# A change to a kernel

A Trainium2 kernel in raw Bass. Each change is traced through the code before it is run; then its result is given, and at the end why.

## The inputs

From the reference program:

~~~python
D_MODEL = 1024
BATCH = 1
SEQ = 2048
DEPTH = 2
DEC_BATCH = 1
DEC_SEQ = 32
PAST_LEN = 1024
CHUNK = 64
N_HEADS = 16
HEAD_DIM = 64
N_KV_HEADS = 4
GQA_GROUP = N_HEADS // N_KV_HEADS
ATTN_WIDTH = N_HEADS * HEAD_DIM
KV_WIDTH = N_KV_HEADS * HEAD_DIM
WINDOW = 128
WINDOW_CHUNKS = WINDOW // CHUNK
POOL_WIDTH = D_MODEL
POOL_WINDOWS = (2, 4, 8, 16)
N_POOL_GROUPS = len(POOL_WINDOWS)
POOL_GROUP_WIDTH = POOL_WIDTH // N_POOL_GROUPS
POOL_HIST = max(POOL_WINDOWS) - 1
N_POOL_LAYERS = (DEPTH + 1) // 2
N_ATTN_LAYERS = DEPTH // 2
NORM_EPS = 1e-6
MASK_VALUE = -1e30
kernel_name = "chunk_streaming_pool_swa_hybrid_step"
_drawn_inputs = setup_inputs
def setup_inputs(seed: int = 0) -> dict:
    key = jax.random.key(seed)
    ks = jax.random.split(key, 18)
    nrm = jax.random.normal
    f32 = jnp.float32
    return {
        "x_prompt": nrm(ks[0], (BATCH, SEQ, D_MODEL), f32),
        "x_sample": nrm(ks[1], (DEC_BATCH, DEC_SEQ, D_MODEL), f32),
        "c_prompt": nrm(ks[2], (BATCH, D_MODEL), f32),
        "c_sample": nrm(ks[3], (DEC_BATCH, D_MODEL), f32),
        "cache_pool": nrm(ks[4], (N_POOL_LAYERS, DEC_BATCH, POOL_HIST, POOL_WIDTH), f32),
        "cache_k": nrm(ks[5], (N_ATTN_LAYERS, DEC_BATCH, min(WINDOW, PAST_LEN), N_KV_HEADS, HEAD_DIM), f32),
        "cache_v": nrm(ks[6], (N_ATTN_LAYERS, DEC_BATCH, min(WINDOW, PAST_LEN), N_KV_HEADS, HEAD_DIM), f32),
        "norm_g": 1.0 + 0.1 * nrm(ks[7], (DEPTH, D_MODEL), f32),
        "ada_w": 0.5 * D_MODEL ** -0.5 * nrm(ks[8], (DEPTH, D_MODEL, 3 * D_MODEL), f32),
        "ada_b": 0.02 * nrm(ks[9], (DEPTH, 3 * D_MODEL), f32),
        "pool_w_in": D_MODEL ** -0.5 * nrm(ks[10], (N_POOL_LAYERS, D_MODEL, 2 * POOL_WIDTH), f32),
        "pool_w_grp": POOL_GROUP_WIDTH ** -0.5 * nrm(ks[11], (N_POOL_LAYERS, N_POOL_GROUPS, POOL_GROUP_WIDTH, POOL_GROUP_WIDTH), f32),
        "pool_scale": 1.0 + 0.1 * nrm(ks[12], (N_POOL_LAYERS, POOL_WIDTH), f32),
        "pool_w_out": POOL_WIDTH ** -0.5 * nrm(ks[13], (N_POOL_LAYERS, POOL_WIDTH, D_MODEL), f32),
        "attn_w_in": D_MODEL ** -0.5 * nrm(ks[14], (N_ATTN_LAYERS, D_MODEL, 2 * ATTN_WIDTH + 2 * KV_WIDTH), f32),
        "attn_sinks": nrm(ks[15], (N_ATTN_LAYERS, N_HEADS), f32),
        "attn_w_out": ATTN_WIDTH ** -0.5 * nrm(ks[16], (N_ATTN_LAYERS, ATTN_WIDTH, D_MODEL), f32),
        "final_g": 1.0 + 0.1 * nrm(ks[17], (D_MODEL,), f32),
    }
def setup_inputs(seed=0):
    import zlib
    import numpy as np
    out = dict(_drawn_inputs(seed))
    spreads = {}
    factors = {'cache_pool': 2.731, 'pool_scale': 3.215, 'attn_sinks': 8.0}
    for name, (base, spread) in spreads.items():
        noise = np.random.default_rng([zlib.crc32(name.encode()), seed]).standard_normal(out[name].shape)
        drawn = base * np.exp(spread * noise) if base else spread * noise
        out[name] = __import__('jax').numpy.asarray(drawn.astype(out[name].dtype))
    for name, factor in factors.items():
        out[name] = (out[name] * factor).astype(out[name].dtype)
    return out
~~~

## The kernel

This version passes the check below. Parts that the changes do not touch are left out, as marked.

~~~python
from contextlib import ExitStack
import concourse.bass as bass
from concourse import mybir
F32 = mybir.dt.float32
F32R = mybir.dt.float32r
I32 = mybir.dt.int32
ALU = mybir.AluOpType
ACT = mybir.ActivationFunctionType
AX_X = mybir.AxisListType.X
P = 128
D_MODEL = 1024
KT = D_MODEL // P
SEQ = 2048
PART = 512
PARTS = SEQ // PART
SAMPLE = 32
COLS = PART + SAMPLE
TILES = PART // P
GROUPS = 4
WINDOWS = (2, 4, 8, 16)
HIST = 16
HEADS = 16
HEAD_DIM = 64
WINDOW = 128
EPS = 1e-6
BIG = 1e33
RING = 4
AHEAD = 2
LANDING = 8
CHUNKS = 3
FORE = 2
EARLY = 24
SHIFT = 2
LOWEST = -3e38
U_PROMPT = 2 * HIST
U_SAMPLE = U_PROMPT + PART + 2 * HIST
U_COLS = U_SAMPLE + SAMPLE
S_COLS = HIST + PART + HIST + SAMPLE
K_CACHE = WINDOW + PART
K_NEW = K_CACHE + WINDOW
K_COLS = K_NEW + SAMPLE
OPENING_BANK = 4
R_ADA_B, R_NORM, R_FINAL, R_POOL, R_C, R_ALL = 0, 48, 64, 72, 80, 96
def slope(h):
    return 2.0 ** (-8.0 * (h + 1) / HEADS)
def spans(c0, w):
    out = []
    if c0 < PART:
        out.append((c0, min(w, PART - c0), 0))
    if c0 + w > PART:
        s = max(c0, PART)
        out.append((s, c0 + w - s, 1))
    return out
class Schedule:
    def __init__(self):
# ... lines 56 to 76 left out
        self.slot, self.before, held, at = [], [], {}, 0
# ... lines 78 to 90 left out
        for st in steps:
# ... lines 92 to 95 left out
        for u in self.units:
            for kind in (u["kind"],
                         "anygate" if u["kind"] in ("gate", "agate") else None,
                         "added" if u["kind"] in ("u", "gate") else None, "kept" if u["kind"] in ("u", "gate", "kv") else None):
                if kind:
                    u["nth_" + kind] = seen.get(kind, 0) + 1
                    seen[kind] = seen.get(kind, 0) + 1
    def split_to(self, j):
        while self.splits <= j:
            self.steps.append(("W", self.splits))
            self.splits += 1
    def tile(self, name):
        self.tiles.append(name)
        return len(self.tiles) - 1
    def group(self, p, j, kind, **more):
        return [self.unit(p, j, kind, b, **more) for b in range(len(self.blocks(p)))]
# ... lines 112 to 125 left out
        self.units.append(dict(u=u, s=self.stage, p=p, j=j, kind=kind, b=b, c0=c0, w=w, bank=bank, prev=self.last_in.get(bank), **more))
# ... lines 127 to 130 left out
    def project(self, u, k_from=0, k_to=KT, split=None):
        self.steps.append(("U", u, k_from, k_to))
        if k_to == KT and self.units[u]["b"] == 0:
            self.split_to((self.units[u]["j"] if split is None else split) + AHEAD)
    def ada(self, count=1):
        for _ in range(count):
            i = self.ada_next
            self.ada_next += 1
            self.steps.append(("ADA", i))
            if i % KT == KT - 1 and i < self.summed:
                self.steps.append(("MR", i // KT))
    def early(self, p, n):
        if p:
            i = EARLY // 3 * (p - 1) + n
            self.steps.append(("FW", i))
    def early_out(self, p, n):
        if p:
            self.steps.append(("FS", EARLY // 3 * (p - 1) + n))
    def early_next(self, p, n):
        i = EARLY // 3 * (p - 1) + n + FORE
        if p and i < EARLY:
            self.steps.append(("FL", i))
    def extra_banks(self, p):
        return (3,) if p else (3, 4)
    def blocks(self, p):
        return [(0, COLS // 2), (COLS // 2, COLS // 2)] if p == 0 else [(0, PART)]
    def out_rows(self, p):
        return ([TILES] if p == 0 else []) + list(range(TILES))
    def pool(self, p):
        s = self.steps
        n_tok = TILES + (p == 0)
        opened = []
        if p == 0:
            for i in range(KT):
                s.append(("FILL", 0 if i == 0 else 1 if i % 2 == 0 and i > 2 else 2, "o"))
                self.ada(1)
            self.split_to(0)
            s.extend([("FILL", 5, "o"), ("MT", 0)])
            for t in range(n_tok):
                s.extend([("FILL", 2 if t else 0, "o"), ("XT", 0, t)])
                if t < 2:
                    s.append(("XS", 0, t))
            s.extend([("HF", k) for k in range(KT)])
            s.append(("FILL", 10, "o"))
            self.split_to(1)
            s.extend([("XS", 0, t) for t in range(2, n_tok)])
            s.append(("NA", 0, 0))
            s.extend([("HS", 0, k) for k in range(KT)])
            tiles = [self.tile(("pin", i)) for i in range(2)]
            late = [self.unit(0, tiles[i], "u", 1, n=i, g=0, i=i) for i in range(2)]
            for i in range(2):
                s.append(("U", late[i], 0, KT))
                self.ada(KT // 2)
            s.extend([("NB", 0), ("MT", 1), ("SH", 0), ("FILL", 3, "s")])
            opened = [[self.unit(0, tiles[i], "u", 0, n=i, g=0, i=i)] for i in range(2)]
        def emit(us):
            for u in us:
                self.project(u)
                if opened and u == opened[0][0]:
                    s.append(("HC",))
                    s.extend([("E1", x) for x in late])
                if p and self.units[u]["n"] == 0:
                    s.append(("NA", p - 1, 1))
                s.append(("E1", u))
        def mixed(g, late):
            lower = []
            j = self.tile(("grp", g))
            for m in range(2):
                for u in self.group(p, j, "z", n=2 * g + m, g=g, m=m):
                    self.project(u)
                    s.extend(late + lower)
                    lower = [("E2", late[0][1])] if late and late[0][0] == "E1" else []
                    late = [("E1", u)]
            s.extend(late + lower + [("E2", late[0][1])])
# ... lines 205 to 207 left out
        for g in range(GROUPS):
            if g == 0:
                held = p == 0
            for i in range(2):
                emit(opened[i] if g == 0 and opened else self.group(p, self.tile(("pin", 2 * g + i)), "u", n=2 * g + i, g=g, i=i))
# ... lines 213 to 227 left out
            for i in range(2):
                us = self.group(p, self.tile(("pin", KT + 2 * g + i)), "gate", n=KT + 2 * g + i, g=g, i=i)
# ... lines 230 to 283 left out
    def next_attention(self, p):
        heads = [("HS", PARTS + p, k) for k in range(KT)]
        return [[("XA", p)]], {3: [("DG", p)], 4: [("NB", PARTS + p)] + heads[:2], 5: heads[2:5], 6: heads[5:]}
    def out_units(self, name, layer, p, plan, behind):
        s = self.steps
        order, made = [], []
        def finish(u, k_from=0):
            self.project(u, k_from)
            s.append(("E1", u))
            if layer == 0 and self.units[u]["b"] == len(self.blocks(p)) - 1:
                if made:
                    s.append(("XM", p, made[-1]))
                made.append(self.units[u]["n"])
        top = 3 + len(self.extra_banks(p)) if layer else 3
        for n in range(KT if (layer, p) != (1, PARTS - 1) else KT - 2):
            j = self.tile((name, n))
# ... lines 300 to 323 left out
    def last_pair(self, p):
        s = self.steps
        pair = [self.tile(("aout", n)) for n in (KT - 2, KT - 1)]
        made = []
        for half in range(2):
# ... lines 329 to 341 left out
        s.extend([(kind, p, t) for kind in ("FT", "FO") for t in (2, 3)])
    def attention(self, p):
# ... lines 344 to 351 left out
        def item(g, hp, tiles):
            a = len(self.items)
            self.items.append(dict(a=a, p=p, g=g, hp=hp, tiles=tiles, sample=tiles == (4,)))
            return a
# ... lines 356 to 388 left out
        for g in range(GROUPS):
            n = 2 * KT + 5 * g
            for what, tile, kind, ks, more in (
# ... lines 392 to 398 left out
                us = self.group(p, self.tile(tile), kind, **more)
# ... lines 400 to 425 left out
def trunk_kernel(nc, I, O):
    sched = Schedule()
    tiles, units, items, steps = sched.tiles, sched.units, sched.items, sched.steps
    with ExitStack() as ctx:
        def sb(name, shape, dt=F32):
            return ctx.enter_context(nc.sbuf_tensor(name, shape, dt))
        def ps(name, shape):
            return ctx.enter_context(nc.psum_tensor(name, shape, F32))
        def sem(name):
            return ctx.enter_context(nc.semaphore(name))
        x_even, x_odd = sb("x_even", [P, KT, COLS]), sb("x_odd", [P, KT, PART])
        h_all_hi = sb("h_all_hi", [P, KT, SHIFT + COLS], F32R)
        with nc.sbuf_tensor("h_full", [P, KT, SHIFT + COLS], F32) as h_full:
            pass
        h_all_lo = sb("h_all_lo", [P, KT, SHIFT + COLS], F32R)
        with nc.sbuf_tensor("opening", [P, LANDING, 1024], F32) as opening:
# ... lines 442 to 444 left out
        with nc.sbuf_tensor("w_raw", [P, RING, KT * P], F32) as w_raw:
# ... lines 446 to 448 left out
        with nc.sbuf_tensor("diag_halves", [P, 10, P], F32R) as diag_halves:
# ... lines 450 to 452 left out
        with nc.sbuf_tensor("chunks", [P, CHUNKS, 1024], F32) as chunks:
            with nc.sbuf_tensor("fore_raw", [P, FORE, 1024], F32) as fore_raw, nc.sbuf_tensor("fore_hi", [P, FORE, 1024], F32R) as fore_hi:
                with nc.sbuf_tensor("mod_second", [P, 1024], F32) as mod_second:
                    pass
        pt_hi, pt_lo = sb("pt_hi", [P, 1024], F32R), sb("pt_lo", [P, 1024], F32R)
        k_hi, k_lo = sb("k_hi", [P, 2, K_COLS], F32R), sb("k_lo", [P, 2, K_COLS], F32R)
        v_st = sb("v_st", [P, 2, TILES + 3, P], F32R)
        kv_t = sb("kv_t", [P, WINDOW + COLS])
        kv_keep = sb("kv_keep", [P, GROUPS, WINDOW])
        silu_g = sb("silu_g", [P, 2, COLS])
        rstd_b = sb("rstd_b", [P, COLS])
        acc = sb("acc", [P, COLS])
        sq = sb("sq", [P, COLS])
        bias = sb("bias", [P, 4, 2 * WINDOW])
        dist = sb("dist", [P, 2 * WINDOW])
        kv_cache = sb("kv_cache", [P, GROUPS, P])
        u_keep, u_last = sb("u_keep", [P, KT, HIST]), sb("u_last", [P, KT, HIST])
        u_cache = sb("u_cache", [P, KT, HIST])
        nat = sb("nat", [P, P])
        ident, ones = sb("ident", [P, P]), sb("ones", [P, P])
        ones_r, rstd_parts = sb("ones_r", [P, P], F32R), sb("rstd_parts", [P, 10], F32R)
        prm_rows, prm = sb("prm_rows", [P, P]), sb("prm", [P, R_ALL])
        c_t, c_s = sb("c_t", [P, 16]), sb("c_s", [P, 16])
# ... lines 476 to 478 left out
        gain = sb("gain", [P, 2, KT, 2])
# ... lines 480 to 494 left out
        h_hi, h_lo, h_raw = h_all_hi[:, :, SHIFT:], h_all_lo[:, :, SHIFT:], h_full[:, :, SHIFT:]
# ... lines 496 to 505 left out
        ps_s, ps_t, ps_o = ps("ps_s", [P, 2, 512]), ps("ps_t", [P, 2, 512]), ps("ps_o", [P, 512])
# ... lines 507 to 520 left out
        w_kept = [sem(f"w_kept{i}") for i in range(RING)]
        w_fetched = [sem(f"w_fetched{i}") for i in range(RING + 1)]
        w_hi_ready, w_lo_ready, ada_done, ada_added = sem("w_hi_ready"), sem("w_lo_ready"), sem("ada_done"), sem("ada_added")
        prm_turned, prm_ready, c_tanh, c_ready, mod_ready = (
            sem("prm_turned"), sem("prm_ready"), sem("c_tanh"), sem("c_ready"), sem("mod_ready"))
        x_first, x_loaded = [sem(f"x_first{t}") for t in range(TILES + 1)], [sem("x_loaded0"), sem("x_loaded1")]
        x_turned, x_put_act, x_put_dve, x_squared = sem("x_turned"), sem("x_put_act"), sem("x_put_dve"), sem("x_squared")
        h_hi_ready, h_lo_ready, h_raw_ready = sem("h_hi_ready"), sem("h_lo_ready"), sem("h_raw_ready")
        h_first_hi, h_first_lo = sem("h_first_hi"), sem("h_first_lo")
        ssum_done, var_ready, rstd_ready, diag_ready, rstd_spread, rb_ready = (
            sem("ssum_done"), sem("var_ready"), sem("rstd_ready"), sem("diag_ready"), sem("rstd_spread"), sem("rb_ready"))
        unit_done, scaled, biased, tanh_ready, gate_ready = (
            sem("unit_done"), sem("scaled"), sem("biased"), sem("tanh_ready"), sem("gate_ready"))
        pooled_ready, pooled_hi, pooled_lo = sem("pooled_ready"), sem("pooled_hi"), sem("pooled_lo")
        y_ready, yz_hi, yz_lo = sem("y_ready"), sem("yz_hi"), sem("yz_lo")
        x_new, sq_ready, acc_ready, x_scaled = sem("x_new"), sem("sq_ready"), sem("acc_ready"), sem("x_scaled")
        q_hi_ready, q_lo_ready = sem("q_hi_ready"), sem("q_lo_ready")
        k_prev, k_hi_half, k_lo_half, k_hi_ready, k_lo_ready = (
            sem("k_prev"), sem("k_hi_half"), sem("k_lo_half"), sem("k_hi_ready"), sem("k_lo_ready"))
# ... lines 540 to 556 left out
        w_hi_dram = nc.dram_tensor("w_hi_kept", (len(kept), P, KT * P), F32, kind="Internal").ap()
        w_lo_dram = nc.dram_tensor("w_lo_kept", (len(kept), P, KT * P), F32, kind="Internal").ap()
        mod_dram = nc.dram_tensor("mod_dram", (6, 2, 2, D_MODEL), F32, kind="Internal").ap()
        x_mid = nc.dram_tensor("x_mid", (PARTS, P, KT, COLS), F32, kind="Internal").ap()
        def own(j):
            return home[j] == j and j not in fore
        def splits(j):
            return sum(1 for i in kept if i <= j and own(i))
        def keeps(j):
            return sum(1 for i in kept if i <= j and slot_of[i] == slot_of[j] and own(i))
        def fore_done(eng):
            for i in range(FORE):
                eng.wait_ge(fore_kept[i], 32 * sum(1 for n in range(EARLY) if n % FORE == i))
            eng.wait_ge(mod_summed, len(sched.mods) - 3)
        def stores(m):
            return 64 * (m - 1)
        def fetches(j):
            return sum(1 for i in range(j + 1) if slot_of[i] == slot_of[j] and not own(i))
        def tile_used(eng, j):
            eng.wait_ge(unit_done, sched.last_unit[j] + 1)
        first, summed_from = sched.first, sched.summed
        mod_at = {m: i + 1 for i, m in enumerate(sched.mods)}
        def ada_slot(i):
            return (i % LANDING, i // LANDING + 1) if i < first else (LANDING + (i - first) % CHUNKS, (i - first) // CHUNKS + 1)
# ... lines 581 to 584 left out
        def bank_of(u):
            return whole_bank(u)[:, shifts(u):512]
        def whole_bank(u):
            return ps_u[u["bank"]] if u["bank"] < 3 else ps_s[:, u["bank"] - 3, :]
        def shifts(u):
            return SHIFT if u["p"] == 0 and u["b"] == 0 and u["kind"] in ("u", "gate") else 0
        loads, per_slot = [], [0] * (RING + 1)
        for j, t in enumerate(tiles):
            if own(j):
                per_slot[slot_of[j]] += 32 if t[0] == "kv" else 16
            loads.append(per_slot[slot_of[j]])
        width = [2 * 2 * P if t[0] == "grp" else KT * P for t in tiles]
        def x_of(p):
            return x_odd if p % 2 else x_even
        def x_halves(p, t):
            if p:
                return ("act", "dve")
            return ("act", "act") if t % 2 == 0 else ("dve", "dve")
        xt = [s for s in steps if s[0] == "XT"]
        xt_at = {s[1:]: n for n, s in enumerate(xt)}
        xt_act = {s[1:]: sum(1 for r in xt[:n + 1] if "act" in x_halves(*r[1:])) for n, s in enumerate(xt)}
        xt_dve = {s[1:]: sum(1 for r in xt[:n + 1] if "dve" in x_halves(*r[1:])) for n, s in enumerate(xt)}
        ft = [s for s in steps if s[0] == "FT"]
        ft_at = {s[1:]: n for n, s in enumerate(ft)}
        ft_nth = {s[1:]: sched.out_rows(s[1]).index(s[2]) for s in ft}
        ft_act = {s[1:]: sum(1 for r in ft[:n + 1] if ft_nth[r[1:]] % 2 == 0) for n, s in enumerate(ft)}
        ft_dve = {s[1:]: sum(1 for r in ft[:n + 1] if ft_nth[r[1:]] % 2 == 1) for n, s in enumerate(ft)}
        def ft_bank(p, t):
            return "s" if ft_nth[(p, t)] == 0 or (p, t) == (PARTS - 1, 3) else "t"
        def ft_from(p, t):
            if p < PARTS - 1:
                return 0
            return KT - 1 if t >= 2 else KT - 2
        def scaled_at(p, t, k):
            return p * KT + k + (2 if p == PARTS - 1 and t >= 2 and k > KT - 2 else 0)
        def norm_span(p, r):
            if p < PARTS - 1 or r < 2:
                return 0, TILES + (p == 0)
            return (0, 2) if r == 2 else (2, 4)
        def ft_halves(p, t):
            if p == PARTS - 1 and t == 2:
                first = next(u for u in units if u["kind"] == "out" and (u["p"], u["layer"], u["n"]) == (p, 1, KT - 1))
                return ps_u[first["bank"]][:, :], ps_u[out_unit[(p, 1, KT - 2)]["bank"]][:, :]
            both = ps_s if ft_bank(p, t) == "s" else ps_t
            return both[:, 0, :], both[:, 1, :]
        def ft_out(p, t):
            out = out_row(p, t)
            if p == PARTS - 1 and t >= 2:
                return [(out[:, 4 * i:4 * i + 4, :], half.rearrange("p (k c) -> p k c", k=4)) for i, half in enumerate(ft_halves(p, t))]
            return [(out, (s_flat if ft_bank(p, t) == "s" else t_flat).rearrange("p (k c) -> p k c", k=KT))]
# ... lines 635 to 641 left out
        def nat_free(eng, key):
            before = sum(nat_size[k] for k in nat_order[:nat_order.index(key)])
            if before:
                eng.wait_ge(nat_stored, before)
        def rows_stored(eng, i, n):
            count = len([m for m in range(n) if m % 4 == i])
            if count:
                eng.wait_ge(y_stored[i], 16 * count)
        norm_order = [s[1:] for s in steps if s[0] == "NA"]
        def norms(p, r):
            return norm_order.index((p, r)) + 1
        def summed(p, r):
            return p + 1 if r == 1 else PARTS + p + r - 1
        def x_row(p, t):
            if p:
                return work[:, t % 2, :]
            return silu_flat if t == TILES else x_in[:, t, :]
        def x_landed(eng, p, t):
            if p:
                eng.wait_ge(x_loaded[t % 2], 16 * (2 * (p - 1) + t // 2 + 1))
            else:
                eng.wait_ge(x_first[t], 16)
        def part_stored(eng, p):
            for i in range(4):
                rows_stored(eng, i, ft_at[(p, TILES - 1)] + 1)
        def out_row(p, t):
            if t == TILES:
                return silu_g[:, :, :].rearrange("p a c -> p (a c)")[:, 0:D_MODEL].rearrange("p (k c) -> p k c", k=KT)
            if p == PARTS - 1:
                return last_row(t).rearrange("p (k c) -> p k c", k=KT)
            return x_of(p)[:, :, t * P:(t + 1) * P]
        def last_row(t):
            return x_even[:, :, :].rearrange("p k c -> p (k c)")[:, t * D_MODEL:(t + 1) * D_MODEL]
        def z_buf(u):
            return sq if u["m"] else acc
        def cols(p):
            return COLS if p == 0 else PART
        def sums(s):
            return KT - 1 if s == 2 * PARTS - 1 else KT
        def tok_span(t):
            return (COLS - P, P - SAMPLE) if t == TILES else (t * P, 0)
        def x_banks(p, t):
            return (ps_t[:, 0, :], ps_t[:, 1, :]) if t % 2 else (ps_s[:, 0, :], ps_s[:, 1, :])
        def item_blocks(it):
            out = []
            for n, t in enumerate(it["tiles"]):
                for e in range(2):
                    out.append((2 * n + e, t, e, WINDOW if (it["p"] == 0 and t == 0) else 0))
            return out
        def score_block(it, at, k0):
            c = at // 2 * 256
            return ps_s[:, at % 2, c:c + WINDOW + SAMPLE] if it["sample"] else ps_s[:, at % 2, c + k0:c + 256]
        def span_of(it):
            if it["sample"]:
                return 0, 4 * SAMPLE
            return (256 if (it["p"] == 0 and it["tiles"][0] == 0) else 0), 1024
# ... lines 698 to 722 left out
            def load_tile(j):
                t = tiles[j]
                if before_in[j] is not None:
                    tile_used(sp, before_in[j])
                    if own(before_in[j]):
                        sp.wait_ge(w_kept[slot_of[j]], 32 * keeps(before_in[j]))
                load_raw(t, w_raw[:, slot_of[j], :], raw_loaded[slot_of[j]])
# ... lines 730 to 890 left out
        def _(pe):
            free = {"s": [], "t": [], "o": []}
            def claim(bank, *readers):
                for s, v in free[bank]:
                    pe.wait_ge(s, v)
                free[bank] = list(readers)
            def split_product(out, pairs, first=True, final=True):
                n = 3 * len(pairs) + (not final)
                i = 0 if first else 1
                n += i
                for whi, wlo, xhi, xlo in pairs:
                    for w, x in ((whi, xhi), (whi, xlo), (wlo, xhi)):
                        last = nc.tensor.matmul(out, w, x, start=(i == 0), stop=(i == n - 1))
                        i += 1
                return last
# ... lines 906 to 913 left out
            for st in steps:
# ... lines 915 to 950 left out
                        last = nc.tensor.matmul(mod_turn[m][:, 2 * k:2 * k + 2], mod_rows[:, 256 * half + at:256 * half + at + P],
                                                pick[:, c, :], start=True, stop=True)
                    last.then_inc(mod_turned, 1)
                elif kind == "XT":
                    _, p, t = st
                    n = xt_at[(p, t)]
                    x_landed(pe, p, t)
                    _, r0 = tok_span(t)
                    readers = {"act": (x_put_act, xt_act[(p, t)]), "dve": (x_put_dve, xt_dve[(p, t)])}
                    claim("ts"[t % 2 == 0], *[readers[e] for e in sorted(set(x_halves(p, t)))])
                    halves = x_banks(p, t)
                    for k in range(KT):
                        last = nc.tensor.transpose(halves[k // 4][:, k % 4 * P:(k % 4 + 1) * P - r0], x_row(p, t)[r0:P, k * P:(k + 1) * P],
                                                   ident[r0:P, r0:P])
                    last.then_inc(x_turned, 1)
                elif kind == "NA" and st[2] > 0:
                    _, p, r = st
                    claim("o", (var_ready, norms(p, r)))
                    if p == PARTS - 1 and r >= 2:
# ... lines 970 to 1001 left out
                elif kind == "U":
                    u, k_from, k_to = units[st[1]], st[2], st[3]
                    p, j, c0, w = u["p"], u["j"], u["c0"], u["w"]
                    if u["u"] == 0:
                        pe.wait_ge(mod_ready, 1)
                    if u["bank"] >= 3:
                        if k_from == 0 and u["bank"] == 3:
# ... lines 1009 to 1035 left out
                    else:
                        if u["kind"] == "out":
                            xh, xl = y_hi, y_lo
                        else:
                            xh, xl = h_all_hi, h_all_lo
                            c0, w = c0 + SHIFT - shifts(u), w + shifts(u)
                            if shifts(u):
                                pe.wait_ge(shift_ready, 1)
                        for k in range(k_from, k_to):
                            if u["u"] == 0:
                                pe.wait_ge(h_first_hi, k + 1)
                                pe.wait_ge(h_first_lo, k + 1)
                            elif u["u"] not in stage_first and u["u"] != 2:
                                pass
                            elif u["kind"] != "out":
                                n = KT * u["s"] + k + 1
                                pe.wait_ge(h_hi_ready, n)
                                pe.wait_ge(h_lo_ready, n)
                            elif u["layer"] == 0:
                                n = z_until[(p, k)]
# ... lines 1056 to 1176 left out
        def _(dve):
            n_chain = [0]
            def link(ins):
                n_chain[0] += 1
                ins.then_inc(dve_chain, 1)
                dve.wait_ge(dve_chain, n_chain[0])
            V = nc.vector
            def spread_halves(src, nt):
                link(V.tensor_copy(rstd_parts[:, 0:nt], src))
                link(V.tensor_tensor(rstd_parts[:, nt:2 * nt], src, rstd_parts[:, 0:nt].bitcast(F32), ALU.subtract))
                V.tensor_tensor(diag_halves[:, 0:2 * nt, :], ident[:, :].unsqueeze(1).to_broadcast([P, 2 * nt, P]),
                                rstd_parts[:, 0:2 * nt].bitcast(F32).unsqueeze(2).to_broadcast([P, 2 * nt, P]), ALU.mult).then_inc(diag_ready, 1)
            def low_half(stage, k):
                l, p = divmod(stage, PARTS)
                dve.wait_ge(h_hi_ready, KT * stage + k + 1)
                dve.wait_ge(h_raw_ready, KT * (stage - PARTS) + k + 1)
                for c, w, v in spans(0, cols(p)):
                    last = V.scalar_tensor_tensor(out=h_lo[:, k, c:c + w], in0=h_raw[:, k, c:c + w], scalar=mod[:, l, k, v:v + 1],
                                                  in1=h_hi[:, k, c:c + w].bitcast(F32), op0=ALU.add, op1=ALU.subtract)
                last.then_inc(h_lo_ready, 1)
# ... lines 1197 to 1221 left out
            link(V.scalar_tensor_tensor(out=c_s[:, :], in0=c_t[:, :], scalar=1.0, in1=prm[:, R_C:R_C + 16], op0=ALU.add, op1=ALU.mult))
            V.tensor_scalar(c_wide[:, :, 0:2], c_pairs, 0.5, None, ALU.mult).then_inc(c_ready, 1)
            link(V.tensor_scalar(half_ps[:, :], prm[:, R_POOL:R_POOL + KT], 0.5, None, ALU.mult))
            for st in steps:
# ... lines 1226 to 1248 left out
                elif kind == "MT":
# ... lines 1250 to 1263 left out
                    if what == 1:
                        link(add)
                        add = V.scalar_tensor_tensor(out=gain[:, l], in0=mod[:, l, ns, :], scalar=1.0,
                                                     in1=prm[:, R_NORM + KT * l:R_NORM + KT * (l + 1)].unsqueeze(2).to_broadcast([P, KT, 2]),
                                                     op0=ALU.add, op1=ALU.mult)
                    add.then_inc(mod_ready, 1)
                    dve.wait_ge(mod_ready, m + 1)
                elif kind == "SH":
                    l = st[1]
                    link(V.tensor_copy(h_all_hi[:, :, 0:SHIFT], mod[:, l, 0:KT, :]))
                    V.tensor_tensor(h_all_lo[:, :, 0:SHIFT], mod[:, l, 0:KT, :], h_all_hi[:, :, 0:SHIFT].bitcast(F32),
                                    ALU.subtract).then_inc(shift_ready, 1)
                elif kind == "XT":
                    _, p, t = st
                    if "dve" in x_halves(p, t):
                        dve.wait_ge(x_turned, xt_at[(p, t)] + 1)
                        if p == 1:
                            dve.wait_ge(ada_done, first)
                            dve.wait_ge(x_squared, TILES + 1)
                        elif p:
                            dve.wait_ge(mid_stored[p % 2], 16 * KT)
                            dve.wait_ge(sq_ready, KT * (p - 1))
                        for half, bank in enumerate(x_banks(p, t)):
                            if x_halves(p, t)[half] == "dve":
                                last = V.tensor_copy(x_of(p)[:, 4 * half:4 * half + 4, t * P:(t + 1) * P], bank[:, :].rearrange("p (k c) -> p k c", k=4))
                        last.then_inc(x_put_dve, 1)
                elif kind == "HF":
                    k = st[1]
                    dve.wait_ge(h_first_hi, k + 1)
                    if k == 0:
                        dve.wait_ge(x_put_dve, xt_dve[(0, TILES - 1)])
                        dve.wait_ge(x_put_act, xt_act[(0, TILES)])
                    for c, w, v in spans(COLS // 2, COLS // 2):
                        last = V.scalar_tensor_tensor(out=h_lo[:, k, c:c + w], in0=x_even[:, k, c:c + w], scalar=gain[:, 0, k, v:v + 1],
                                                      in1=h_hi[:, k, c:c + w].bitcast(F32), op0=ALU.mult, op1=ALU.subtract)
                    last.then_inc(h_first_lo, 1)
                elif kind == "HS":
                    _, stage, k = st
                    l, p = divmod(stage, PARTS)
                    if l:
                        if k == 0:
                            dve.wait_ge(mid_loaded, 32 * (p + 1))
                            dve.wait_ge(rb_ready, stage + 1)
                            dve.wait_ge(mod_ready, mod_at[(1, 0)])
                            dve.wait_ge(unit_done, 1 + next(u["u"] for u in reversed(units) if u["kind"] in ("gate", "agate") and u["s"] == stage - 1))
                        for c, w, v in spans(0, cols(p)):
# ... lines 1310 to 1318 left out
                    if k == 0:
                        dve.wait_ge(x_put_dve, xt_dve[(p, TILES - 1)])
                        dve.wait_ge(x_put_act, xt_act[(p, TILES if p == 0 else TILES - 1)])
                    for c, w, v in spans(0, cols(p) if stage else COLS // 2):
                        last = V.scalar_tensor_tensor(out=h_lo[:, k, c:c + w], in0=x_of(p)[:, k, c:c + w], scalar=gain[:, l, k, v:v + 1],
                                                      in1=h_hi[:, k, c:c + w].bitcast(F32), op0=ALU.mult, op1=ALU.subtract)
                    last.then_inc(h_lo_ready, 1)
                elif kind == "NA":
                    _, p, r = st
                    nt = TILES + (p == 0)
                    if r == 0:
                        dve.wait_ge(x_squared, xt_at[(p, nt - 1)] + 1)
                        src = ss[:, 0:nt]
                    else:
                        dve.wait_ge(ssum_done, summed(p, r))
                        src = ps_o[:, slice(*norm_span(p, r))]
                    if norms(p, r) > 1:
                        dve.wait_ge(rstd_ready, norms(p, r) - 1)
                    V.tensor_scalar(var[:, slice(*norm_span(p, r))], src, 1.0 / D_MODEL, EPS, ALU.mult, ALU.add).then_inc(var_ready, 1)
                    if r == 0:
                        dve.wait_ge(rstd_ready, norms(p, r))
                        if p:
                            dve.wait_ge(x_turned, xt_at[(p, TILES - 1)] + 1)
                            dve.wait_ge(x_squared, xt_at[(p, TILES - 1)] + 1)
                        if p:
                            spread_halves(rstd[:, 0:nt], nt)
                        else:
                            V.tensor_tensor(diag[:, 0:nt, :], ident[:, :].unsqueeze(1).to_broadcast([P, nt, P]),
                                            rstd[:, 0:nt].unsqueeze(2).to_broadcast([P, nt, P]), ALU.mult).then_inc(diag_ready, 1)
                elif kind == "DG":
                    p = st[1]
# ... lines 1350 to 1356 left out
                elif kind == "E1":
# ... lines 1358 to 1363 left out
                    if k in ("u", "gate"):
                        if p == 0 and u["b"] == 0:
                            V.tensor_copy(wb[:, u["n"], :], whole_bank(u)[:, 0:SHIFT])
                        dve.wait_ge(rb_ready, u["s"] + 1)
                        V.tensor_tensor(bank[:, 0:w], bank[:, 0:w], rstd_b[:, c0:c0 + w], ALU.mult).then_inc(scaled, 1)
                    elif k == "z":
                        i = u["m"]
                        gates = [x for x in units if x["kind"] == "gate" and x["p"] == p and x["g"] == u["g"] and x["i"] == i and x["b"] == u["b"]]
                        dve.wait_ge(gate_ready, gates[0]["nth_anygate"])
                        V.scalar_tensor_tensor(out=z_buf(u)[:, c0:c0 + w], in0=bank[:, 0:w], scalar=half_ps[:, u["n"]:u["n"] + 1],
                                               in1=silu_g[:, i, c0:c0 + w], op0=ALU.mult, op1=ALU.mult).then_inc(y_ready, 1)
                    else:
                        l, n = u["layer"], u["n"]
# ... lines 1377 to 1487 left out
                elif kind == "SM":
# ... lines 1489 to 1511 left out
                    link(V.scalar_tensor_tensor(out=m2(neg_max), in0=m2(row_max), scalar=-1.0, in1=ns, op0=ALU.mult, op1=ALU.min))
                    V.tensor_tensor(m2(sink_arg), m2(neg_max), ns, ALU.subtract).then_inc(max_ready, 1)
                elif kind == "SR":
                    it = items[st[1]]
# ... lines 1516 to 1521 left out
                elif kind == "PLO":
# ... lines 1523 to 1525 left out
                    o, e = span_of(it)
                    V.tensor_tensor(pt_lo[:, o:e], t_flat[:, o:e], pt_hi[:, o:e].bitcast(F32), ALU.subtract).then_inc(pt_lo_ready, 1)
                elif kind == "OG":
                    it = items[st[1]]
# ... lines 1530 to 1562 left out
        def _(act):
            A = nc.scalar.activation
            owned = [st[1] for st in steps if st[0] == "W"]
            def keep_tile(j):
                act.wait_ge(w_hi_ready, splits(j))
                act.wait_ge(w_lo_ready, splits(j))
                n, i = width[j], kept.index(j)
                act.dma_start(w_hi_dram[i, :, 0:n], w_hi[:, slot_of[j], 0:n].bitcast(F32)).then_inc(w_kept[slot_of[j]], 16)
                act.dma_start(w_lo_dram[i, :, 0:n], w_lo[:, slot_of[j], 0:n].bitcast(F32)).then_inc(w_kept[slot_of[j]], 16)
            act.wait_ge(prm_turned, 1)
            A(prm[:, :], t_flat[:, 0:R_ALL], ACT.Copy).then_inc(prm_ready, 1)
            act.wait_ge(prm_ready, 1)
            A(c_t[:, :], prm[:, R_C:R_C + 16], ACT.Tanh, scale=0.5).then_inc(c_tanh, 1)
            for st in steps:
                kind = st[0]
                if kind == "W":
                    j = st[1]
                    act.wait_ge(raw_loaded[slot_of[j]], loads[j])
                    A(w_hi[:, slot_of[j], 0:width[j]], w_raw[:, slot_of[j], 0:width[j]], ACT.Copy).then_inc(w_hi_ready, 1)
                    if j - 1 in owned:
                        keep_tile(j - 1)
                    if j + 1 not in owned:
                        keep_tile(j)
                elif kind == "FW":
                    i = st[1]
                    act.wait_ge(fore_loaded[i % FORE], sum(32 if tiles[fore[n]][0] == "kv" else 16 for n in range(i + 1) if n % FORE == i % FORE))
                    A(fore_hi[:, i % FORE, :], fore_raw[:, i % FORE, :], ACT.Copy).then_inc(fore_hi_ready, 1)
                elif kind == "MR":
                    m = st[1]
                    if m < 3:
# ... lines 1593 to 1596 left out
                    if m in (1, 2):
                        act.wait_ge(mod_turned, m)
                    A(mod_rows, mod_bank[m], ACT.Copy).then_inc(mod_rows_ready, 1)
                elif kind == "XT":
                    _, p, t = st
                    n = xt_at[(p, t)]
                    c0, r0 = tok_span(t)
                    act.wait_ge(x_turned, n + 1)
                    if "act" in x_halves(p, t):
                        if p == 1:
# ... lines 1607 to 1609 left out
                        for half, bank in enumerate(x_banks(p, t)):
                            if x_halves(p, t)[half] == "act":
                                last = A(x_of(p)[:, 4 * half:4 * half + 4, c0 + r0:c0 + P],
                                         bank[:, :].rearrange("p (k c) -> p k c", k=4)[:, :, 0:P - r0], ACT.Copy)
                        last.then_inc(x_put_act, 1)
                elif kind == "XS":
                    _, p, t = st
# ... lines 1617 to 1622 left out
                        act.wait_ge(var_ready, norms(p - 1, 0))
                        act.wait_ge(y_ready, sum(1 for x in units if x["kind"] == "z" and x["p"] < p))
                    if p == 0:
                        act.wait_ge(x_turned, n + 1)
                    if p and n > xt_at[(1, 0)]:
                        act.wait_ge(x_squared, n)
                    row = x_row(p, t)[r0:P, 0:D_MODEL]
                    dump = silu_g[:, :, :].rearrange("p a c -> p (a c)")[:, 0:D_MODEL]
                    A(dump if p else row, row, ACT.Square, accum_out=ss[r0:P, t:t + 1]).then_inc(x_squared, 1)
                elif kind == "HF":
                    k = st[1]
                    if k == 0:
                        act.wait_ge(x_put_dve, xt_dve[(0, TILES - 1)])
                        act.wait_ge(x_put_act, xt_act[(0, TILES)])
                        act.wait_ge(mod_ready, 1)
                    for c, w, v in spans(COLS // 2, COLS // 2):
                        last = A(h_hi[:, k, c:c + w], x_even[:, k, c:c + w], ACT.Copy, scale=gain[:, 0, k, v:v + 1])
                    last.then_inc(h_first_hi, 1)
                elif kind == "HS":
                    _, stage, k = st
                    l, p = divmod(stage, PARTS)
                    if k == 0:
                        if l:
                            act.wait_ge(mid_loaded, 32 * (p + 1))
                        else:
                            act.wait_ge(x_put_dve, xt_dve[(p, TILES - 1)])
                            act.wait_ge(x_put_act, xt_act[(p, TILES if p == 0 else TILES - 1)])
                        act.wait_ge(mod_ready, mod_at[(l, 1)])
                        if l:
                            act.wait_ge(mod_ready, mod_at[(1, 0)])
                        if stage:
                            act.wait_ge(unit_done, 1 + next(u["u"] for u in reversed(units) if u["kind"] in ("gate", "agate") and u["s"] == stage - 1))
# ... lines 1655 to 1673 left out
                elif kind == "E1":
# ... lines 1675 to 1677 left out
                    if k in ("u", "gate", "kv", "q", "agate"):
# ... lines 1679 to 1706 left out
                        elif k == "kv":
                            A(kv_t[:, WINDOW + c0:WINDOW + c0 + w], bank[:, 0:w], ACT.Copy).then_inc(biased, 1)
                        if k in ("gate", "agate"):
                            if k == "gate":
# ... lines 1711 to 1714 left out
                                if p and u["g"] == 0 and u["i"] == 0:
                                    act.wait_ge(x_squared, xt_at[(p, TILES - 1)] + 1)
                                before = [x for x in units if x["kind"] == "z" and 8 * x["p"] + x["n"] < n - 1 + 0 and x["u"] < u["u"]]
                                if before:
# ... lines 1719 to 1850 left out
        def _(pool):
            G = nc.gpsimd
# ... lines 1853 to 1946 left out
_INS = ['x_prompt', 'x_sample', 'c_prompt', 'c_sample', 'cache_pool', 'cache_k', 'cache_v', 'norm_g', 'ada_w', 'ada_b',
        'pool_w_in', 'pool_w_grp', 'pool_scale', 'pool_w_out', 'attn_w_in', 'attn_sinks', 'attn_w_out', 'final_g']
_KV = (1, 1, WINDOW, 4, HEAD_DIM)
_OUTS = [(1, SEQ, D_MODEL), (1, SAMPLE, D_MODEL), (1, 1, HIST - 1, D_MODEL), _KV, _KV, (1, 1, HIST - 1, D_MODEL), _KV, _KV]
def kernel(**inputs):
# ... lines 1952 to 1956 left out
    for name in _INS:
        a = _np.ascontiguousarray(inputs[name])
        arrays[f"in_{name}_dram"] = a
        ins[name] = nc.dram_tensor(f"in_{name}_dram", a.shape, mybir.dt.from_np(a.dtype), kind="ExternalInput").ap()
    outs = [nc.dram_tensor(f"out_{i}_dram", shape, F32, kind="ExternalOutput").ap() for i, shape in enumerate(_OUTS)]
# ... lines 1962 to 1965 left out
~~~

## The check

Each version is built for the chip and then run in the instruction-level simulator with its race detector on. The run must end, and the outputs must be finite and agree with the reference within bounds. A version can fail by a data race, a semaphore race, a deadlock, NaN or inf, wrong values, a read of memory that it has not written, or a refusal by the build. The simulator fills memory that was never written with NaN and refuses most reads of bytes that still belong to an earlier tile.

## Change 1, to the kernel above

~~~diff
--- before.py
+++ after.py
@@ -167,13 +167,12 @@
             self.split_to(0)
             s.extend([("FILL", 5, "o"), ("MT", 0)])
             for t in range(n_tok):
-                s.extend([("FILL", 2 if t else 0, "o"), ("XT", 0, t)])
-                if t < 2:
-                    s.append(("XS", 0, t))
-            s.extend([("HF", k) for k in range(KT)])
-            s.append(("FILL", 10, "o"))
-            self.split_to(1)
-            s.extend([("XS", 0, t) for t in range(2, n_tok)])
+                s.extend([("FILL", (0, 2, 2, 1, 1)[t], "o"), ("XT", 0, t)])
+                if t == 0:
+                    self.split_to(1)
+            s.extend([("HX", 0), ("HF", 0), ("HF", 1), ("HX", 1)] + [("HF", k) for k in range(2, KT)])
+            s.append(("FILL", 6, "o"))
+            s.extend([("XS", 0, t) for t in range(n_tok)])
             s.append(("NA", 0, 0))
             s.extend([("HS", 0, k) for k in range(KT)])
             tiles = [self.tile(("pin", i)) for i in range(2)]
@@ -463,6 +462,7 @@
         rstd_b = sb("rstd_b", [P, COLS])
         acc = sb("acc", [P, COLS])
         sq = sb("sq", [P, COLS])
+        h_sample = sq[:, 0:KT * SAMPLE].rearrange("p (k c) -> p k c", k=KT)
         bias = sb("bias", [P, 4, 2 * WINDOW])
         dist = sb("dist", [P, 2 * WINDOW])
         kv_cache = sb("kv_cache", [P, GROUPS, P])
@@ -527,6 +527,7 @@
         x_turned, x_put_act, x_put_dve, x_squared = sem("x_turned"), sem("x_put_act"), sem("x_put_dve"), sem("x_squared")
         h_hi_ready, h_lo_ready, h_raw_ready = sem("h_hi_ready"), sem("h_lo_ready"), sem("h_raw_ready")
         h_first_hi, h_first_lo = sem("h_first_hi"), sem("h_first_lo")
+        h_sample_full, h_sample_hi, h_sample_lo = sem("h_sample_full"), sem("h_sample_hi"), sem("h_sample_lo")
         ssum_done, var_ready, rstd_ready, diag_ready, rstd_spread, rb_ready = (
             sem("ssum_done"), sem("var_ready"), sem("rstd_ready"), sem("diag_ready"), sem("rstd_spread"), sem("rb_ready"))
         unit_done, scaled, biased, tanh_ready, gate_ready = (
@@ -597,7 +598,7 @@
         def x_of(p):
             return x_odd if p % 2 else x_even
         def x_halves(p, t):
-            if p:
+            if p or t == TILES - 1:
                 return ("act", "dve")
             return ("act", "act") if t % 2 == 0 else ("dve", "dve")
         xt = [s for s in steps if s[0] == "XT"]
@@ -957,7 +958,8 @@
                     x_landed(pe, p, t)
                     _, r0 = tok_span(t)
                     readers = {"act": (x_put_act, xt_act[(p, t)]), "dve": (x_put_dve, xt_dve[(p, t)])}
-                    claim("ts"[t % 2 == 0], *[readers[e] for e in sorted(set(x_halves(p, t)))])
+                    claim("ts"[t % 2 == 0], *[readers[e] for e in sorted(set(x_halves(p, t)))],
+                          *([(h_sample_full, 2)] if (p, t) == (0, TILES) else []))
                     halves = x_banks(p, t)
                     for k in range(KT):
                         last = nc.tensor.transpose(halves[k // 4][:, k % 4 * P:(k % 4 + 1) * P - r0], x_row(p, t)[r0:P, k * P:(k + 1) * P],
@@ -1043,6 +1045,8 @@
                                 pe.wait_ge(shift_ready, 1)
                         for k in range(k_from, k_to):
                             if u["u"] == 0:
+                                pe.wait_ge(h_sample_hi, 1)
+                                pe.wait_ge(h_sample_lo, 1)
                                 pe.wait_ge(h_first_hi, k + 1)
                                 pe.wait_ge(h_first_lo, k + 1)
                             elif u["u"] not in stage_first and u["u"] != 2:
@@ -1287,16 +1291,25 @@
                             if x_halves(p, t)[half] == "dve":
                                 last = V.tensor_copy(x_of(p)[:, 4 * half:4 * half + 4, t * P:(t + 1) * P], bank[:, :].rearrange("p (k c) -> p k c", k=4))
                         last.then_inc(x_put_dve, 1)
+                elif kind == "HX" and st[1] == 0:
+                    dve.wait_ge(x_turned, xt_at[(0, TILES)] + 1)
+                    dve.wait_ge(mod_ready, 1)
+                    for half, bank in enumerate(x_banks(0, TILES)):
+                        V.tensor_tensor(h_sample[:, 4 * half:4 * half + 4, :], bank.rearrange("p (k c) -> p k c", k=4)[:, :, 0:SAMPLE],
+                                        gain[:, 0, 4 * half:4 * half + 4, 1:2].to_broadcast([P, 4, SAMPLE]), ALU.mult).then_inc(h_sample_full, 1)
+                elif kind == "HX":
+                    dve.wait_ge(h_sample_full, 2)
+                    dve.wait_ge(h_sample_hi, 1)
+                    V.tensor_tensor(h_lo[:, :, PART:COLS], h_sample, h_hi[:, :, PART:COLS].bitcast(F32), ALU.subtract).then_inc(h_sample_lo, 1)
                 elif kind == "HF":
                     k = st[1]
                     dve.wait_ge(h_first_hi, k + 1)
                     if k == 0:
                         dve.wait_ge(x_put_dve, xt_dve[(0, TILES - 1)])
-                        dve.wait_ge(x_put_act, xt_act[(0, TILES)])
-                    for c, w, v in spans(COLS // 2, COLS // 2):
-                        last = V.scalar_tensor_tensor(out=h_lo[:, k, c:c + w], in0=x_even[:, k, c:c + w], scalar=gain[:, 0, k, v:v + 1],
-                                                      in1=h_hi[:, k, c:c + w].bitcast(F32), op0=ALU.mult, op1=ALU.subtract)
-                    last.then_inc(h_first_lo, 1)
+                        dve.wait_ge(x_put_act, xt_act[(0, TILES - 1)])
+                    tok = slice(COLS // 2, PART)
+                    V.scalar_tensor_tensor(out=h_lo[:, k, tok], in0=x_even[:, k, tok], scalar=gain[:, 0, k, 0:1],
+                                           in1=h_hi[:, k, tok].bitcast(F32), op0=ALU.mult, op1=ALU.subtract).then_inc(h_first_lo, 1)
                 elif kind == "HS":
                     _, stage, k = st
                     l, p = divmod(stage, PARTS)
@@ -1579,8 +1592,9 @@
                     j = st[1]
                     act.wait_ge(raw_loaded[slot_of[j]], loads[j])
                     A(w_hi[:, slot_of[j], 0:width[j]], w_raw[:, slot_of[j], 0:width[j]], ACT.Copy).then_inc(w_hi_ready, 1)
-                    if j - 1 in owned:
-                        keep_tile(j - 1)
+                    for late in (0, 1) if j == 2 else (j - 1,) if j > 2 else ():
+                        if late in owned:
+                            keep_tile(late)
                     if j + 1 not in owned:
                         keep_tile(j)
                 elif kind == "FW":
@@ -1629,15 +1643,18 @@
                     row = x_row(p, t)[r0:P, 0:D_MODEL]
                     dump = silu_g[:, :, :].rearrange("p a c -> p (a c)")[:, 0:D_MODEL]
                     A(dump if p else row, row, ACT.Square, accum_out=ss[r0:P, t:t + 1]).then_inc(x_squared, 1)
+                elif kind == "HX":
+                    if st[1]:
+                        act.wait_ge(h_sample_full, 2)
+                        A(h_hi[:, :, PART:COLS], h_sample, ACT.Copy).then_inc(h_sample_hi, 1)
                 elif kind == "HF":
                     k = st[1]
                     if k == 0:
                         act.wait_ge(x_put_dve, xt_dve[(0, TILES - 1)])
-                        act.wait_ge(x_put_act, xt_act[(0, TILES)])
+                        act.wait_ge(x_put_act, xt_act[(0, TILES - 1)])
                         act.wait_ge(mod_ready, 1)
-                    for c, w, v in spans(COLS // 2, COLS // 2):
-                        last = A(h_hi[:, k, c:c + w], x_even[:, k, c:c + w], ACT.Copy, scale=gain[:, 0, k, v:v + 1])
-                    last.then_inc(h_first_hi, 1)
+                    tok = slice(COLS // 2, PART)
+                    A(h_hi[:, k, tok], x_even[:, k, tok], ACT.Copy, scale=gain[:, 0, k, 0:1]).then_inc(h_first_hi, 1)
                 elif kind == "HS":
                     _, stage, k = st
                     l, p = divmod(stage, PARTS)
~~~

### Trace

1. The hunks, in order.
   - `pool`: FILL counts change. `split_to(1)` moves behind `XT 0 0`. `("HX", 0)` and `("HX", 1)` are added. All five XS steps move behind the HF steps.
   - `h_sample` is a view of `sq[:, 0:256]`, shaped [P, 8, 32].
   - Three semaphores are added: `h_sample_full`, `h_sample_hi`, `h_sample_lo`.
   - `x_halves`: tile (0, 3) becomes act plus dve.
   - PE XT: the claim for (0, 4) gains the reader `(h_sample_full, 2)`.
   - PE U: unit 0 gains two waits.
   - DVE: HX 0 and HX 1 are new, and HF is narrowed to columns 272:512.
   - ACT: `keep_tile` timing changes, HX 1 is new, and HF is narrowed.

2. Column coverage. COLS = 544, so the second block is 272..544. HF writes 272..511 of `h_hi`/`h_lo`. HX 1 writes `PART:COLS` = 512..543 for all eight k. HS stage 0 still writes 0..271. The union is complete, with no column written twice. The old spans(272, 272) gave (272, 240, 0) and (512, 32, 1), so gain index 0 for HF and `1:2` for the sample are the right variants.

3. HX 0 shapes. For t = 4, `tok_span` gives (416, 96), and each transpose writes 128 - 96 = 32 columns at `k % 4 * 128` of bank k // 4. The view `rearrange(...)[:, :, 0:SAMPLE]` reads exactly those, [P, 4, 32] per half. The gain slice is [P, 4, 1], broadcast to [P, 4, 32]. Only one tensor input lies in PSUM, and the output is fp32 SBUF. The operands are legal, and no unwritten PSUM column is read.

4. Counters after the `x_halves` change. Acts are t = 0, 2, 3, 4, so `xt_act` is 1, 1, 2, 3, 4. Dves are t = 1, 3, so `xt_dve` at t = 3 is 2. The lists are computed from `x_halves`, and both handlers test it by name. HF waits `x_put_act` 3 and `x_put_dve` 2, which covers all prompt columns of `x_even`. For t = 3 the halves are `ps_t[:, 0]` and `ps_t[:, 1]`, each 512 fp32, one bank each. ACT and DVE are therefore in different banks there.

5. Does a reader of `x_even[:, :, 512:544]` lose its wait, since HF now waits for xt_act 3 and not 4? HF no longer reads those columns. HS stage 0, k = 0, still waits `x_put_act` for `(p, TILES)` = 4 on both engines. ACT and DVE work after that is behind it.

6. Reuse of ps_s after tile 4. `claim` sets the readers to `x_put_act` 4 and `h_sample_full` 2, so the next claimant of "s" waits for both HX 0 halves. An ADA or MT step that uses ps_s without a claim is in left-out code. PE meets ADA 8 and later only after U 0, which now waits `h_sample_hi` and `h_sample_lo`, and both of those follow HX 0's reads.

7. Do ACT and DVE read the same bank at once? In XT 4, `x_halves(0, 4)` is ("act", "act"), so ACT copies `ps_s[:, 0]` and `ps_s[:, 1]` after `x_turned` 5. HX 0 on DVE waits the same `x_turned` 5 and `mod_ready` 1, and reads the same two banks. Nothing orders the pair. As bytes this is read against read, so no value in a data-race sense depends on the order. The Trainium skill's PSUM page, though, counts ScalarE-read with VectorE-read on one bank and quadrant as a collision on the chip. Whether the simulator's detector treats two reads so, no printed line says. This stays open as the main risk.

8. HX chain. DVE runs HX 0 (full becomes 2), HF 0, HF 1, then HX 1, which waits full 2 and `h_sample_hi` 1. ACT runs HF 0, HF 1, then HX 1, which waits full 2 and raises hi. DVE HF 0 needs `h_first_hi` 1, and ACT's HF needs nothing of HX. HX 0 needs only PE's transposes and MT 0. There is no cycle. Each new semaphore has one incrementing engine; full is raised by two DVE instructions and waited only at 2. The same-engine read of `h_sample` in DVE HX 1 has its semaphore wait.

9. PE side. `late[0]` is the first unit made, so it has u = 0, b = 1, and it waits `h_sample_hi`/`h_sample_lo` 1 plus the HF counts. Unit 1 follows on PE in program order. Units 2 and 3 have b = 0, columns 0..271. Later b = 1 units also follow U 0.

10. Is `sq` busy during the opening? Besides HX 0, the printed writers are z units with m = 1. XS at p = 0 dumps into its own row, not `sq`. The first z comes after U 0, thus after HX 1's reads on both engines: ACT's read raises `h_sample_hi` and DVE's raises `h_sample_lo`. A hidden alias on `sq` among the left-out lines cannot be excluded, but none is printed.

11. Moved XS. The x rows must survive until the squares. XT for p = 1 on DVE waits `x_squared` TILES + 1 before writing `x_odd`; ACT's waits there are left out. XS order stays 0..4, so `xt_at + 1` counts still hold, and NA 0 0 waits 5. In-place squares still wait `x_turned` n + 1. After its in-place square, tile 4's row in `silu_flat` is first overwritten by gate work after NA. W 1 preceded XS 2..4 already; now it also precedes XS 0 and 1. `x_in`'s declaration is left out, but the p = 1 wait points to `x_odd`, not to a weight slot.

12. W 1 behind XT 0. ACT waits `raw_loaded` for slot 1, first use of the ring, where `before_in` is presumably None, so no PE use is awaited. The sync queue's order of loads is left out. W 0 was already ahead of XT 0, and nothing printed makes tile 1's load wait on ACT work after XT 0.

13. `keep_tile`. At j = 0 and 1 nothing is kept; at j = 2 tiles 0 and 1; at j = 3 tile 2; so each is stored once if 2 is owned. The trigger `j + 1 not in owned` is false for 0 and 1. A load into slot 0 again is tile 4, needing `w_kept[0]` 32, given at W 2, which precedes W 4. W 2 comes from `split_to(0 + AHEAD)` and uses ring slot 2; its `keep_tile` calls also wait `w_hi_ready` and `w_lo_ready` for tiles 0 and 1. No cycle and no double count. `w_hi` slots 0 and 1 are not rewritten before the store, since the next raw load waits on `w_kept`.

14. FILL counts (0, 2, 2, 1, 1) index t = 0..4 for n_tok = 5, in range. A zero count existed before at t = 0.

15. Weighing. Values, coverage, counters and waits agree in every printed place. The riskiest new access is DVE's HX 0 read of ps_s. Its overwrite is closed by the extra reader in `claim`; its overlap with ACT's reads of the same banks is left unordered, and could be reported as a bank conflict if reads against reads count. No other fault was found, so a pass is the likelier forecast, with the bank conflict as the runner-up.

Verdict before the run: it passes the check (chance of passing: 72 in 100).

### Result

The version failed with a data race.

~~~text
PsumBankConflict: PSUM bank conflict (core 0): DVE READ(ps_s) and the earlier Activation READ(ps_s) both use PSUM bank 3, partitions 0-31, and nothing orders them: the earlier instruction is Activation instruction #11 and engine DVE is only synchronized with Activation instructions through #9.
Prior Instruction I-16625 : ACT Activation wait:S[x_turned]>=5 out=[dt.float32@x_even_set+512:[[4352, 128], [544, 4], [1, 32]]] in=[dt.float32@ps_s_set:[[1024, 128], [128, 4], [1, 32]], 0, 1, 0] func=ActivationFunctionType.Copy 
Current Instruction I-12377 : DVE TensorTensor wait:S[mod_ready]>=1 out=[dt.float32@sq_set:[[544, 128], [1, 128]]] in=[dt.float32@ps_s_set:[[1024, 128], [128, 4], [1, 32]], dt.float32@gain_set+1:[[32, 128], [2, 4], [0, 32]]] op=AluOpType.mult  update:S[h_sample_full]++1
~~~

## Trying a fix

Step 7 found it. The Current line is DVE's `HX 0` `tensor_tensor`; the Prior line is ACT's `XT 0 4` copy of half 0 (instruction #11, DVE synchronized through #9), both in PSUM bank 3. DVE needs `x_put_act` 4, which the second copy raises, covering both halves.

~~~diff
--- before.py
+++ after.py
@@ -1294,4 +1294,5 @@
                 elif kind == "HX" and st[1] == 0:
                     dve.wait_ge(x_turned, xt_at[(0, TILES)] + 1)
+                    dve.wait_ge(x_put_act, xt_act[(0, TILES)])
                     dve.wait_ge(mod_ready, 1)
                     for half, bank in enumerate(x_banks(0, TILES)):
~~~

`x_put_act` reaches 4 only with ACT's second copy of tile 4, so both banks are ordered before either DVE read. ACT meets `XT 0 4` before any HF or HX step and needs no DVE result from `HX 0` there, so no cycle appears. Values and buffers stay as they were. The remaining risk is a second fault behind the first, likely in a left-out alias of `sq` or in a bank used without a claim. Chance of passing: 87 in 100.

The patched version passed the check.

The run confirms that DVE's wait for `x_put_act` 4 removes the conflict and that no second fault shows in the check; the patched version was not run on a chip. The patch cures the fault. It gives up the overlap of the DVE reads with ACT's copies, and the first DVE read also waits for the copy of the other bank. The older `x_turned` wait is now implied by the new one. The extra reader in `claim` makes the next claimant of `ps_s` wait for DVE's reads. Unit 0's waits for `h_sample_hi` and `h_sample_lo` also put later PE work behind those reads, and no run shows whether the extra reader is needed as well.

## Why change 1 failed

The Trainium skill's PSUM page gives the rule: two engines that access one bank and quadrant at the same time conflict, even read against read. A shared wait on PE's transposes orders neither reader behind the other. Before the change DVE did not read tile 4's banks; its first use of those columns, in HF, read `x_even` behind `x_put_act` at `xt_act[(0, TILES)]`.

On a chip the reads may overlap, since one increment releases both. The page reports `PSUM_COLLISION`, status 1004 and mostly wrong data for colliding readers. That is not run here.

The trace in hindsight. Step 7 found the exact pair and both banks, and wrote "Nothing orders the pair". It then left the matter open with "no printed line says" whether reads count, and step 15 forecast a pass. The page it cited answers for the chip, and that pointed to a failure, although the check's text does not name bank conflicts. The assumption left unchecked was that a checker might exempt reads.

Step 11 inferred where `x_in` lives from a wait on p = 1; its declaration is left out, so that remains an inference and not a printed fact. Step 1 says that all five XS steps move behind the HF steps, but XS 2 to 4 already stood there; only XS 0 and 1 moved across them. The recounted numbers in steps 2, 3, 4 and 13 hold.

To carry over. When a change gives a second engine a read of a PSUM bank and 32-partition quadrant that another engine also reads, look for a chain of waits, direct or through other engines, that puts one read behind the other. A shared wait on the producer does not order them, and reads that overlap in time still conflict.
